# A change to a kernel

A Trainium2 kernel in raw Bass. Each change is traced through the code before it is run; then its result is given, and at the end why.

## The inputs

From the reference program:

~~~python
D_MODEL = 1024
BATCH = 1
SEQ = 512
DEPTH = 1
N_RET_HEADS = 8
RET_HEAD_DIM = D_MODEL // N_RET_HEADS
RET_WIDTH = N_RET_HEADS * RET_HEAD_DIM
RET_CHUNK = 128
ROPE_BASE = 10000.0
CONV_WIDTH = D_MODEL
CONV_GROUPS = 8
CONV_K = 3
FFN_HIDDEN = -(-8 * D_MODEL // (3 * 256)) * 256
EPS = 1e-6
N_MOD = 6
IN_SPLITS = [RET_WIDTH, RET_WIDTH, RET_WIDTH, RET_WIDTH,
             CONV_WIDTH, CONV_WIDTH, CONV_WIDTH,
             D_MODEL, D_MODEL]
IN_COLS = sum(IN_SPLITS)
N_DIFF_HEADS = 4
DIFF_HEAD_DIM = 64
DIFF_V_DIM = 2 * DIFF_HEAD_DIM
DIFF_WIDTH = N_DIFF_HEADS * DIFF_V_DIM
N_MLSTM_HEADS = 4
MLSTM_QK_DIM = 64
MLSTM_V_DIM = 128
MLSTM_WIDTH = N_MLSTM_HEADS * MLSTM_V_DIM
MIX_WIDTH = DIFF_WIDTH + MLSTM_WIDTH
CONV_WIDTH_2 = 4
CHUNK = 64
Q_BLOCK = 128
D_FF = 4 * D_MODEL
ROPE_THETA = 10000.0
IN_WIDTH = sum(IN_SIZES)
IN_OFFSETS = tuple(int(o) for o in np.cumsum(IN_SIZES)[:-1])
CONV_CH = 2 * N_MLSTM_HEADS * MLSTM_QK_DIM
_drawn_inputs = setup_inputs
def setup_inputs(seed=0):
    out = dict(first_inputs(seed))
    for name, value in second_inputs(seed + 1).items():
        if name != "x":
            out[name + "_2"] = value
    return out
def setup_inputs(seed=0):
    import zlib
    import numpy as np
    out = dict(_drawn_inputs(seed))
    spreads = {}
    factors = {'norm_mix_g': 8.0,
     'norm_ffn_g': 64.0,
     'conv_b_2': 8.0,
     'b_igate_2': 64.0,
     'lambda_k2_2': 6.128,
     'ret_w_out': 3.312}
    for name, (base, spread) in spreads.items():
        noise = np.random.default_rng([zlib.crc32(name.encode()), seed]).standard_normal(out[name].shape)
        drawn = base * np.exp(spread * noise) if base else spread * noise
        out[name] = __import__('jax').numpy.asarray(drawn.astype(out[name].dtype))
    for name, factor in factors.items():
        out[name] = (out[name] * factor).astype(out[name].dtype)
    return out
~~~

## The kernel

This version passes the check below. Parts that the changes do not touch are left out, as marked.

~~~python
from contextlib import ExitStack
import numpy as np
import concourse.bass as bass
from concourse import mybir
F32 = mybir.dt.float32
F32R = mybir.dt.float32r
ALU = mybir.AluOpType
ACT = mybir.ActivationFunctionType
AX = mybir.AxisListType
P = 128
D = 1024
S = 512
KC = D // P
NB = S // P
UC = 256
BUFS = 2
EPS = 1e-6
HEAD = 128
DQK = 64
BIG = 1e30
TRI = [512, 384, 256, 128]
TRI_AT = [0, 512, 896, 1152]
U_CONV = 0
U_COUT = 12
U_RET = 20
U_GA = 36
U_ROUT = 40
U_MIX = 44
U_FFN = 48
# ... lines 30 to 34 left out
U_MLP = 99
U_END = 131
X_H1, X_CV, X_RET, X_MRG, X_H2, X_HID, X_H3, X_O, X_H4, X_HID2 = 0, 4, 8, 12, 16, 20, 31, 35, 43, 47
C_ID, C_MS, C_MQ, C_COS2, C_SIN2, C_INVF = 0, 128, 256, 384, 896, 1408
C_ALL = C_INVF + 1
# ... lines 40 to 45 left out
Z_ALL = 9232
QAT = [0, 128, 384, 768]
LAMBDA_INIT = 0.2
def done(u):
    return u + 1 + BUFS
def free(u):
    return u + 1
class Steps:
    def __init__(self, eng, sem):
        self.eng, self.sem, self.n, self.at = eng, sem, 0, 0
    def link(self, ins):
        self.n += 1
        ins.then_inc(self.sem, 1)
        self.eng.wait_ge(self.sem, self.at + self.n)
    def loop(self, start, end, per):
        return _StepLoop(self, start, end, per)
class _StepLoop:
    def __init__(self, steps, start, end, per):
        self.s, self.start, self.end, self.per = steps, start, end, per
        self.ctx = ExitStack()
    def __enter__(self):
        i = self.ctx.enter_context(self.s.eng.Fori(self.start, self.end))
        self.was, self.n0 = self.s.at, self.s.n
        self.s.at = self.was + (i - self.start) * self.per if self.start else self.was + i * self.per
        return i
    def __exit__(self, *e):
        r = self.ctx.__exit__(*e)
        if e[0] is None:
            assert self.s.n - self.n0 == self.per, (self.s.n - self.n0, self.per)
            self.s.at = self.was
            self.s.n = self.n0 + self.per * (self.end - self.start)
        return r
def program(nc, t_in, out):
    ctx = ExitStack()
    with ctx:
        def sb(name, shape, dt=F32, c=ctx):
            return c.enter_context(nc.sbuf_tensor(name, shape, dt))
        X = sb("x_res", [P, KC, S])
# ... lines 84 to 98 left out
        sqp = sb("sqp", [P, 2, S])
        rstd = sb("rstd", [P, S])
        tmp = sb("tmp", [P, 2, S])
        rope1 = sb("rope1", [P, 2, S])
        em2 = sb("em2", [P, S])
        pm_2 = sb("pm_2", [P, TRI[2]])
        Z = sb("work", [P, Z_ALL])
# ... lines 106 to 112 left out
        G = ctx.enter_context(nc.psum_tensor("gemm_ps", [P, 4, S], F32))
        T = ctx.enter_context(nc.psum_tensor("tail_ps", [P, 4, S], F32))
        sems = {}
        def sm(name):
            if name not in sems:
                sems[name] = ctx.enter_context(nc.semaphore(name))
            return sems[name]
# ... lines 120 to 125 left out
        def zv(a, n, w):
            return Z[:, a:a + n * w].rearrange("p (n w) -> p n w", n=n)
# ... lines 128 to 131 left out
        FIRST_SLOTS = 6
        def ada_first(t):
            k = t % FIRST_SLOTS
            return att[:, 2048 * k:2048 * (k + 1)] if k < 4 else ada[:, k - 4]
        qq, kk, sw, gg = zv(0, 2, S), zv(1024, 2, S), zv(3072, 2, S), zv(4096, 2, S)
        vv = zv(2048, NB, UC)
# ... lines 138 to 150 left out
        small_rope = sqp[:, 1]
        xr = acc
        pr = [[att[:, 1280 * (2 * k + c):1280 * (2 * k + c + 1)] for c in range(2)] for k in range(2)]
        pt, dsq, drs = att[:, 5120:6400], att[:, 6400:6400 + S], att[:, 6400 + S:6400 + 2 * S]
# ... lines 155 to 164 left out
        def sel(h):
            return ident[0:4, h:h + 1].to_broadcast([4, P])
# ... lines 167 to 169 left out
        POOL_SQ = {k: (1, k in (4, 16, 20, 24)) for k in (4, 5, 6, 16, 17, 18, 20, 21, 22, 24, 25, 26)}
        POOL_SQ.update({k: (k % 2, k < 10) for k in range(8, 14)})
        POOL_SQ = {k: POOL_SQ[k] for k in sorted(POOL_SQ)}
        def bc2(ap):
            return ap.unsqueeze(1).to_broadcast([P, 2, S])
        def ps(p):
            return G[:, 2 * p:2 * p + 2, :]
        def sq_buf(k):
            return sqp[:, :, :] if k % 2 == 0 else (u_cv if k < 4 else spare)
        def w(name):
            return t_in[name][0].rearrange("(t p) n -> p t n", p=P)
        S_BANK = [(0, 0), (1, 0), (2, 0), (1, 384)]
        Q_BANK = [(1, 384), (2, 0), (1, 0), (0, 0)]
        def turned(h, b):
            q, at = S_BANK[b]
            if h == 3:
                return T[:, q, at:at + TRI[b]]
            return (T[:, 3, 0:S], G[:, 3, 0:TRI[1]], T[:, 3, 0:TRI[2]], G[:, 3, TRI[1]:S])[b]
        def pv_bank(h):
            return G[:, 3] if h < 3 else T[:, 3]
        def var_bank(h):
            return T[:, 3] if h < 3 else T[:, 0]
        block = ctx.enter_context(nc.Block())
        @block.sync
        def _(sp):
            def at(n):
                return n if isinstance(n, int) else sp.snap(n)
            def load(u, p, src, kc=KC):
                sp.wait_ge(sm("lo_split"), free(u))
                sp.sem_inc(sm("loads"), 1)
                sp.dma_start(raw[:, p, 0:kc], src).then_inc(sm(f"raw_in{p}"), 16)
            def pair(name, n):
                return w(name)[:, :, bass.ds(at(n), UC)]
# ... lines 203 to 212 left out
            def load_ada_first(t):
                if t >= FIRST_SLOTS:
                    sp.wait_ge(sm("ada_used"), done(t - FIRST_SLOTS))
                sp.dma_start(ada_first(t), t_in["ada_w"][0][t * P:(t + 1) * P, 0:2048])\
                    .then_inc(sm(f"ada_first{t % FIRST_SLOTS}"), 16)
            def load_ada(a, p, third, t):
                src = t_in["ada_w"][0][bass.ds(at(t * P), P), third * 2048:(third + 1) * 2048]
                sp.wait_ge(sm("ada_used"), free(a))
                sp.sem_inc(sm("loads"), 1)
                sp.dma_start(ada[:, p], src).then_inc(sm(f"ada_in{p}"), 16)
# ... lines 223 to 240 left out
            with sp.Fori(0, 2) as i:
                for k in range(6):
                    if k < 5:
                        col = (6144, 5120, 4096)[(k + 1) % 3] + (k + 1) // 3 * UC
                        load(U_CONV + 6 * i + k + 1, (k + 1) % 2, pair("w_in", col + i * 2 * UC))
                    else:
                        load(U_CONV + 6 * i + 6, 0, pair("w_in", 6144 + 2 * UC + i * (8192 - 6144 - 2 * UC)))
                    if k < 4:
# ... lines 249 to 269 left out
                with sp.Fori(0, 2) as i:
                    for m in range(2):
                        load(ph + 2 * i + m, m, pair(name, col + (2 * i + m) * UC))
            def ffn_loads(u, base, pairs, kc):
                with sp.Fori(0, pairs) as i:
                    load(u + 2 * i, 0, pair("ffn_w_gate", base * P + i * UC))
                    load(u + 2 * i + 1, 1, pair("ffn_w_up", base * P + i * UC))
                with sp.Fori(0, 2) as i:
                    for m in range(2):
                        src = t_in["ffn_w_down"][0][bass.ds(at(base * P), kc * P), bass.ds(at(i * 2 * UC + m * UC), UC)]
                        load(u + 2 * pairs + 2 * i + m, m, src.rearrange("(t p) n -> p t n", p=P), kc)
            with sp.Fori(0, 2) as g:
                ffn_loads(U_FFN + 12 * g, g * 8, 4, 8)
            ffn_loads(U_FFN + 24, 16, 3, 6)
            for k, kind in enumerate(IN2):
                u = U_IN2 + k
                if kind == "gates":
                    sp.wait_ge(sm("lo_split"), free(u))
                    src = w("w_in_2")[:, :, 3072:3080].rearrange("p t (g c) -> p t g c", g=2)
                    for g in range(2):
                        sp.dma_start(raw[:, u % 2, :, 32 * g:32 * g + 4], src[:, :, g, :])\
                            .then_inc(sm("gate_w_in" if g else f"raw_in{u % 2}"), 16)
                else:
                    load(u, u % 2, pair("w_in_2", IN2_COL[kind]))
            for m in range(4):
                load(U_OUT2 + m, (U_OUT2 + m) % 2, pair("w_out_2", m * UC))
            with sp.Fori(0, 4) as g:
                for m in range(8):
                    u = U_MLP + 8 * g + m
                    p = (U_MLP + m) % 2
                    if m < 4:
                        load(u, p, pair("w_up_2", g * D + m * UC))
                    else:
                        src = t_in["w_down_2"][0][bass.ds(at(g * D), D), (m - 4) * UC:(m - 3) * UC]
                        load(u, p, src.rearrange("(t p) n -> p t n", p=P))
            ov = out[0].rearrange("(b p) d -> p b d", p=P)
            for j in range(4):
                sp.wait_ge(sm("out_ready"), j + 1)
                sp.dma_start(ov[:, :, j * UC:(j + 1) * UC], out_tok[:, :, j * UC:(j + 1) * UC])\
                    .then_inc(sm("out_sent"), 16)
            sp.wait_ge(sm("out_sent"), 64)
        @block.gpsimd
        def _(pool):
            TWO_PI = 2 * np.pi
            parts, rest = [], TWO_PI
            for k in range(3):
                q = 2.0 ** (np.floor(np.log2(rest)) - 7)
                parts.append(float(np.floor(rest / q) * q))
                rest -= parts[-1]
            parts.append(float(np.float32(rest)))
            ROUND = 1.5 * 2.0 ** 23
            step = Steps(pool, sm("pool_step"))
            step.link(pool.memset(u_pad[:, :, 0:2], 0.0))
            step.link(pool.memset(ones[:, :], 1.0))
            pool.sem_inc(sm("pads"), 1)
            ang, n, prod = rope1[:, 0], rope1[:, 1], small_rope
            pool.wait_ge(sm("pos_in"), 16)
            pool.wait_ge(sm("con_in"), 16)
            pool.wait_ge(sm("sq_used"), 4)
            step.link(pool.tensor_copy(ang, rope1[:, 1].bitcast(mybir.dt.int32)))
            step.link(pool.tensor_scalar(ang, ang, con[:, C_INVF:C_INVF + 1], None, ALU.mult))
            for turn in range(2):
                step.link(pool.tensor_scalar(n, ang, float(1 / TWO_PI), ROUND, ALU.mult, ALU.add))
                step.link(pool.tensor_scalar(n, n, -ROUND, None, ALU.add))
                for part in parts:
                    step.link(pool.tensor_scalar(prod, n, part, None, ALU.mult))
                    step.link(pool.tensor_tensor(ang, ang, prod, ALU.subtract))
            step.link(pool.tensor_scalar(n, ang, float(np.pi / 2), -TWO_PI, ALU.is_gt, ALU.mult))
            step.link(pool.tensor_tensor(n, n, ang, ALU.add))
            step.link(pool.tensor_scalar(n, n, float(np.pi / 2), 3.1415925, ALU.add, ALU.min))
            step.link(pool.tensor_scalar(n, n, -3.1415925, None, ALU.max))
            step.link(pool.tensor_scalar(ang, ang, 3.1415925, -3.1415925, ALU.min, ALU.max))
            pool.sem_inc(sm("angles"), 1)
            for k in POOL_SQ:
                if k == 16:
                    pool.wait_ge(sm("rstd_ready"), 3)
                    pool.wait_ge(sm("x_split"), X_H3 + 4)
                    for j in range(4):
                        xp = X[:, 2 * j:2 * j + 2]
                        step.link(pool.tensor_tensor(xp, xp, bc2(rope1[:, 0]), ALU.mult))
                        for c in (2 * j, 2 * j + 1):
                            ins = pool.tensor_scalar(X[:, c], X[:, c], col1[:, 64 + c:65 + c], None, ALU.mult)
                        ins.then_inc(sm("x_block1"), 1)
                        pool.wait_ge(sm("x_block1"), j + 1)
                pool.wait_ge(sm("sq_ready"), k + 1)
                s, (o, first) = sq_buf(k), POOL_SQ[k]
                if first:
                    pool.tensor_tensor(sq_sum[o], s[:, 0], s[:, 1], ALU.add).then_inc(sm("sq_used"), 1)
                else:
                    step.link(pool.tensor_tensor(sq_sum[o], sq_sum[o], s[:, 0], ALU.add))
                    pool.tensor_tensor(sq_sum[o], sq_sum[o], s[:, 1], ALU.add).then_inc(sm("sq_used"), 1)
                pool.wait_ge(sm("sq_used"), k + 1)
        @block.scalar
        def _(act):
            step = Steps(act, sm("act_step"))
            a = act.activation
            def hi(u, p):
                act.wait_ge(sm(f"raw_in{p}"), 8 * u - 8 * p + 16)
                act.wait_ge(sm("unit_done"), free(u))
                a(w_hi[:, p], raw[:, p], ACT.Copy).then_inc(sm("hi_split"), 1)
            def split_hi(dst, src, scale=1.0):
                return a(dst, src, ACT.Copy, scale=scale).then_inc(sm("x_hi"), 1)
            def rms(n_sq, bank, dst=rstd, width=D, ready="rstd_ready"):
                act.wait_ge(sm("sq_used"), n_sq)
                step.link(a(dst[:, :], T[:, bank], ACT.Ln, scale=1.0 / width, bias=EPS))
                a(dst[:, :], dst[:, :], ACT.Exp, scale=-0.5).then_inc(sm(ready), 1)
            def squares(k, src):
                if k >= 2:
                    act.wait_ge(sm("sq_used"), k - 1)
                a(sq_buf(k), src, ACT.Square).then_inc(sm("sq_ready"), 1)
            act.wait_ge(sm("col1_ready"), 1)
            a(cs[:, :], col1[:, 96:104], ACT.Silu).then_inc(sm("cs_ready"), 1)
            for t in range(KC):
                act.wait_ge(sm("x_t"), t + 1)
                a(X[:, t], G[:, t % 4], ACT.Copy).then_inc(sm("x_ready"), 1)
            for j in range(4):
                act.wait_ge(sm("x_ready"), 2 * j + 2)
                squares(j, X[:, 2 * j:2 * j + 2])
            rms(4, 1)
            hi(0, 0)
            act.wait_ge(sm("xr_ready"), 4)
            for j in range(4):
                act.wait_ge(sm("gs_ready"), j + 1)
                for c in (2 * j, 2 * j + 1):
                    ins = a(h_hi[:, c], xr[:, c], ACT.Identity, scale=gs[:, c:c + 1], bias=mod[:, c:c + 1])
                ins.then_inc(sm("x_hi"), 1)
            with act.Fori(0, 2) as i:
# ... lines 397 to 424 left out
            with step.loop(0, 4, 1) as i:
                u = U_RET + 4 * i
                for m in range(2):
# ... lines 428 to 430 left out
                    if m == 0:
                        act.wait_ge(sm("evac"), free(u) + 1)
                    else:
                        act.wait_ge(sm("rotated"), 2 * i + 1)
                    a(sw[64:128], G[0:64, 2 * m:2 * m + 2], ACT.Copy)
# ... lines 436 to 473 left out
            def ffn_up(u, pairs, xb):
                with act.Fori(0, pairs) as i:
                    hi(u + 2 * i + 1, 1)
                    act.wait_ge(sm("unit_done"), done(u + 2 * i))
                    act.wait_ge(sm("evac"), free(u + 2 * i) + 1)
                    a(gate, ps(0), ACT.Silu).then_inc(sm("gate_ready"), 1)
                    hi(u + 2 * i + 2, 0)
                    act.wait_ge(sm("evac"), done(u + 2 * i + 1))
                    split_hi(ga_hi[:, bass.ds(2 * i, 2), :], tmp[:, :, :])
# ... lines 483 to 508 left out
            act.wait_ge(sm("sq2_ready"), 1)
            step.link(a(rstd[:, :], rstd[:, :], ACT.Ln, scale=1.0 / D, bias=EPS))
            a(rstd[:, :], rstd[:, :], ACT.Exp, scale=-0.5).then_inc(sm("rstd2_ready"), 1)
            act.wait_ge(sm("lam_dots"), 1)
            a(lam_row[:, 2:4], lam_row[:, 0:2], ACT.Exp).then_inc(sm("lam_exp"), 1)
# ... lines 514 to 578 left out
            def softmax_exp(h, c):
                bank = T if c == 0 else G
                act.wait_ge(sm("nmax"), 2 * h + c + 1)
                for b in range(NB):
                    wd = P * (b + 1)
                    q, at = Q_BANK[b]
                    k = slice(4 * c + b, 4 * c + b + 1)
                    ins = a(pr[h % 2][c][:, QAT[b]:QAT[b] + wd], bank[:, q, at:at + wd], ACT.Exp, scale=DQK ** -0.5,
                            bias=nmax[h % 2][:, k], accum_out=sums[h % 2][:, k])
                ins.then_inc(sm("p_ready"), 1)
            def turned_copy(h, blocks):
                for b in blocks:
                    ins = a(pt[:, TRI_AT[b]:TRI_AT[b] + TRI[b]], turned(h, b), ACT.Copy)
                ins.then_inc(sm("pt_ready"), 1)
# ... lines 593 to 625 left out
            def mlp_up(u):
                for m in range(4):
                    p = (U_MLP + m) % 2
                    hi(u + m + 1, 1 - p)
                    if isinstance(u, int) and u == U_MLP and m == 0:
                        rms(24, 1)
                    act.wait_ge(sm("evac"), done(u + m))
                    a(ga_hi[:, 2 * m:2 * m + 2], tmp[:, :, :], ACT.Square).then_inc(sm("x_hi"), 1)
            def mlp(u):
                mlp_up(u)
                for m in range(4):
                    hi(u + 5 + m, (U_MLP + m + 1) % 2)
            mlp(U_MLP)
            with act.Fori(1, 3) as g:
                mlp(U_MLP + 8 * g)
            mlp_up(U_MLP + 24)
            for j in range(4):
                u = U_MLP + 28 + j
                if u + 1 < U_END:
                    hi(u + 1, (u + 1) % 2)
                act.wait_ge(sm("evac"), done(u))
                squares(24 + j, acc[:, 2 * j:2 * j + 2])
            rms(28, 0)
            for j in range(4):
                act.wait_ge(sm("out_turned"), j + 1)
                a(out_tok[:, :, j * UC:(j + 1) * UC],
                  G[:, 2 * (j % 2):2 * (j % 2) + 2].rearrange("p a (b c) -> p (a b) c", b=2), ACT.Copy)\
                    .then_inc(sm("out_ready"), 1)
        @block.vector
        def _(dve):
            step = Steps(dve, sm("dve_step"))
            tt, ts, stt, cp = dve.tensor_tensor, dve.tensor_scalar, dve.scalar_tensor_tensor, dve.tensor_copy
            for name in ("lo_split", "unit_done", "evac", "ada_used", "scores_used"):
                dve.sem_inc(sm(name), BUFS)
            def lo(u, p):
                dve.wait_ge(sm("hi_split"), u + 1)
                tt(w_lo[:, p], raw[:, p], w_hi[:, p].bitcast(F32), ALU.subtract).then_inc(sm("lo_split"), 1)
            def evacuated(u):
                dve.wait_ge(sm("evac"), done(u - 1))
                dve.sem_inc(sm("evac"), 1)
            def split_lo(k, dst, src, hi_part):
                dve.wait_ge(sm("x_hi"), k + 1)
                tt(dst, src, hi_part.bitcast(F32), ALU.subtract).then_inc(sm("x_split"), 1)
                dve.wait_ge(sm("x_split"), k + 1)
            def ada_add(a, p, t):
                dve.wait_ge(sm(f"ada_in{p}"), 8 * (a - KC) - 8 * p + 16)
                stt(ada_sum, ada[:, p], cs[:, bass.ds(t, 1)], ada_sum, ALU.mult, ALU.add).then_inc(sm("ada_used"), 1)
                dve.wait_ge(sm("ada_used"), done(a))
            def ada_cols(third):
                dve.wait_ge(sm("mod_done"), third)
                step.link(tt(mod[:, 16 * third:16 * third + 16], T[:, 0, 0:16],
                             col1[:, 16 * third:16 * third + 16], ALU.add))
            dve.wait_ge(sm("turned1"), 1)
            cp(col1[:, :], T[:, 0, 0:N1]).then_inc(sm("col1_ready"), 1)
            step.link(dve.memset(ada_sum, 0.0))
            dve.wait_ge(sm("cs_ready"), 1)
            for t in range(KC):
                dve.wait_ge(sm(f"ada_first{t % FIRST_SLOTS}"), 16 * (t // FIRST_SLOTS) + 16)
                stt(ada_sum, ada_first(t), cs[:, t:t + 1], ada_sum, ALU.mult, ALU.add).then_inc(sm("ada_used"), 1)
                dve.wait_ge(sm("ada_used"), done(t))
                if t >= 4:
                    j = t - 4
                    dve.wait_ge(sm("rstd_ready"), 1)
                    dve.wait_ge(sm("x_ready"), 8)
                    tt(xr[:, 2 * j:2 * j + 2], X[:, 2 * j:2 * j + 2], bc2(rstd[:, :]), ALU.mult)\
                        .then_inc(sm("xr_ready"), 1)
            dve.wait_ge(sm("xr_ready"), 4)
            dve.wait_ge(sm("turned2"), 1)
            cp(col2[:, :], T[:, 2, 0:N2]).then_inc(sm("col2_ready"), 1)
            dve.wait_ge(sm("col2_ready"), 1)
            tt(gain12, col1[:, 64:72], col2[:, 0:8], ALU.mult).then_inc(sm("gain12_ready"), 1)
            dve.wait_ge(sm("gain12_ready"), 1)
            lo(0, 0)
            for j in range(5):
                if j < 4:
                    dve.wait_ge(sm("mod1_part"), j + 1)
                    for k in (2 * j, 8 + 2 * j):
                        ins = tt(mod[:, k:k + 2], T[:, j, k:k + 2], col1[:, k:k + 2], ALU.add)
                    step.link(ins)
                    k = slice(2 * j, 2 * j + 2)
                    stt(gs[:, k], mod[:, 8 + 2 * j:10 + 2 * j], 1.0, col1[:, 48 + 2 * j:50 + 2 * j], ALU.add, ALU.mult)\
                        .then_inc(sm("gs_ready"), 1)
                    dve.wait_ge(sm("gs_ready"), j + 1)
                    for n in range(2):
                        c = 2 * j + n
                        ins = ts(norm_tmp[j % 2][:, n], xr[:, c], gs[:, c:c + 1], mod[:, c:c + 1], ALU.mult, ALU.add)
                    ins.then_inc(sm("x32"), 1)
                if j >= 1:
                    c = slice(2 * j - 2, 2 * j)
                    dve.wait_ge(sm("x32"), j)
                    split_lo(X_H1 + j - 1, h_lo[:, c], norm_tmp[(j - 1) % 2], h_hi[:, c])
            step.link(dve.memset(ada_sum, 0.0))
            with step.loop(0, 2, 4) as i:
                for jj in range(2):
                    for m in range(3):
                        k = 3 * jj + m
                        u = U_CONV + 6 * i + k
                        j = 2 * i + jj
                        p = k % 2
                        lo(u + 1, 1 - p)
                        dve.wait_ge(sm("unit_done"), done(u))
                        if m == 0:
                            cp(u_cv, ps(p)).then_inc(sm("evac"), 1)
                        elif m == 1:
                            if k == 1:
                                dve.wait_ge(sm("pads"), 1)
                            dve.wait_ge(sm("evac"), done(u - 1))
                            tt(u_pad[:, :, 2:2 + S], ps(p), u_cv, ALU.mult).then_inc(sm("evac"), 1)
                            dve.wait_ge(sm("evac"), done(u))
                            dve.wait_ge(sm("conv0"), j + 1)
                            for tap in (1, 2):
                                for n in range(2):
                                    ins = stt(cv[:, n], u_pad[:, n, tap:tap + S],
                                              col1[:, bass.ds(72 + 8 * tap + 2 * j + n, 1)], cv[:, n],
                                              ALU.mult, ALU.add)
                                step.link(ins)
                        else:
                            tt(cv, ps(p), cv, ALU.mult).then_inc(sm("evac"), 1)
                            dve.wait_ge(sm("evac"), done(u))
                            split_lo(X_CV + j, ga_lo[:, bass.ds(2 * j, 2), :], cv, ga_hi[:, bass.ds(2 * j, 2), :])
                        if k < 4:
                            ada_add(8 + 4 * i + k, k % 2, 4 * i + k)
            dve.wait_ge(sm("mod_done"), 1)
            step.link(dve.memset(ada_sum, 0.0))
            ada_cols(1)
            with dve.Fori(0, 4) as i:
                u = U_COUT + 2 * i
                lo(u + 1, 1)
                ada_add(16 + 2 * i, 0, 2 * i)
                dve.wait_ge(sm("gb_ready"), i + 1)
                evacuated(u)
                lo(u + 2, 0)
                ada_add(17 + 2 * i, 1, 2 * i + 1)
                dve.wait_ge(sm("unit_done"), done(u + 1))
                tt(acc[:, bass.ds(2 * i, 2), :], ps(1), tmp[:, :, :], ALU.mult).then_inc(sm("evac"), 1)
            ada_cols(2)
            step.link(stt(gs[:, 8:16], mod[:, 32:40], 1.0, col1[:, 56:64], ALU.add, ALU.mult))
            dve.wait_ge(sm("rope_ready"), 1)
            lo(U_RET + 1, 1)
            with step.loop(0, 4, 5) as i:
                u = U_RET + 4 * i
                for m, dst in ((0, qq), (1, kk)):
                    if m == 1:
                        lo(u + 2, 0)
                    dve.wait_ge(sm("swapped"), 2 * i + m + 1)
                    tt(dst, ps(m), bc2(rope1[:, 0]), ALU.mult).then_inc(sm("evac"), 1)
                    step.link(tt(sw, sw, bc2(rope1[:, 1]), ALU.mult))
                    dve.wait_ge(sm("evac"), done(u + m))
                    tt(dst, dst, sw, ALU.add).then_inc(sm("rotated"), 1)
                lo(u + 3, 1)
                def decayed(h):
                    dve.wait_ge(sm("scores"), 2 * i + h + 1)
                    for b in range(NB):
                        bank, at = S_BANK[b]
                        ins = tt(pp[h][:, TRI_AT[b]:TRI_AT[b] + TRI[b]], T[:, bank, at:at + TRI[b]],
                                 decay[:, h, 0:TRI[b]], ALU.mult)
                    ins.then_inc(sm("scores_used"), 1)
# ... lines 783 to 790 left out
                decayed(1)
                lo(u + 4, 0)
                dve.wait_ge(sm("g_ready"), i + 1)
                evacuated(u + 3)
                lo(u + 5, 1)
                dve.wait_ge(sm("y_rstd"), i + 1)
                step.link(tt(tmp[:, :, :], T[:, 2:4], sw, ALU.mult))
# ... lines 798 to 800 left out
            with dve.Fori(0, 2) as i:
                for m in range(2):
                    dve.wait_ge(sm("ga_ready"), 2 * i + m + 1)
                    evacuated(U_GA + 2 * i + m)
                    lo(U_GA + 2 * i + m + 2, m)
            with dve.Fori(0, 2) as i:
                for m in range(2):
# ... lines 808 to 814 left out
                    split_lo(X_MRG + 2 * i + m, h_lo[:, c, :], tmp[:, :, :], h_hi[:, c, :])
                    lo(u + 2, m)
            def add_pair(u, j, p, gain):
                dve.wait_ge(sm("unit_done"), done(u))
                for n in range(2):
                    c = bass.ds(2 * j + n, 1) if not isinstance(j, int) else slice(2 * j + n, 2 * j + n + 1)
                    gcol = mod[:, bass.ds(gain + 2 * j + n, 1)]
                    ins = stt(X[:, c, :][:, 0], G[:, 2 * p + n], gcol, X[:, c, :][:, 0], ALU.mult, ALU.add)
                ins.then_inc(sm("evac"), 1)
            for j in range(4):
                u = U_MIX + j
                if j >= 1:
                    lo(u + 1, (u + 1) % 2)
                add_pair(u, j, u % 2, 16)
                dve.wait_ge(sm("evac"), done(u))
                for c in (2 * j, 2 * j + 1):
                    ins = ts(xg[:, c], X[:, c], gs[:, 8 + c:9 + c], None, ALU.mult)
                step.link(ins)
            dve.wait_ge(sm("rstd_ready"), 2)
            for j in range(5):
                if j < 4:
                    tt(norm_tmp[j % 2], xg[:, 2 * j:2 * j + 2], bc2(rstd[:, :]), ALU.mult).then_inc(sm("x32"), 1)
                if j >= 1:
                    dve.wait_ge(sm("x32"), 4 + j)
# ... lines 839 to 845 left out
            def ffn_up(u, pairs, xk, gk):
                with dve.Fori(0, pairs) as i:
                    lo(u + 2 * i + 1, 1)
                    dve.wait_ge(sm("gate_ready"), gk + i + 1)
                    evacuated(u + 2 * i)
                    lo(u + 2 * i + 2, 0)
                    dve.wait_ge(sm("unit_done"), done(u + 2 * i + 1))
                    tt(tmp[:, :, :], ps(1), gate, ALU.mult).then_inc(sm("evac"), 1)
                    dve.wait_ge(sm("evac"), done(u + 2 * i + 1))
                    split_lo(xk + i, ga_lo[:, bass.ds(2 * i, 2), :], tmp[:, :, :], ga_hi[:, bass.ds(2 * i, 2), :])
            with dve.Fori(0, 2) as g:
                u = U_FFN + 12 * g
                ffn_up(u, 4, X_HID + 4 * g, 4 * g)
                with dve.Fori(0, 2) as i:
                    for m in range(2):
                        v = u + 8 + 2 * i + m
                        lo(v + 1, 1 - m)
                        add_pair(v, 2 * i + m, m, 40)
            ffn_up(U_FFN + 24, 3, X_HID + 8, 8)
            def scaled_lo(k, dst, hi_part, gain, j):
                dve.wait_ge(sm("x_hi"), k + 1)
                for n in range(2):
                    c = 2 * j + n
                    ins = stt(dst[:, c], X[:, c], gain[:, c:c + 1], hi_part[:, c].bitcast(F32), ALU.mult, ALU.subtract)
                ins.then_inc(sm("x_split"), 1)
                dve.wait_ge(sm("x_split"), k + 1)
            for j in range(4):
                u = U_FFN + 30 + j
                lo(u + 1, (u + 1) % 2)
                add_pair(u, j, u % 2, 40)
                dve.wait_ge(sm("evac"), done(u))
# ... lines 877 to 881 left out
            dve.tensor_reduce(lam_row[:, 0:2], lr[:, 256:384].rearrange("p (a b) -> p a b", a=2), AX.X, ALU.add)\
                .then_inc(sm("lam_dots"), 1)
            lo(U_IN2 + 1, 1)
            lo(U_IN2 + 2, 0)
            r1 = rope1[:, 0]
            dve.wait_ge(sm("rstd_ready"), 3)
            step.link(tt(rstd[:, :], r1, r1, ALU.mult))
            tt(rstd[:, :], rstd[:, :], T[:, 1], ALU.mult).then_inc(sm("sq2_ready"), 1)
            dve.wait_ge(sm("rstd2_ready"), 1)
            tt(rstd[:, :], rstd[:, :], r1, ALU.mult).then_inc(sm("r12_ready"), 1)
            dve.wait_ge(sm("r12_ready"), 1)
            def evac2(k):
                u, kind = U_IN2 + k, IN2[k]
                p = u % 2
                if kind[:2] in ("dq", "dk"):
                    n = ("dq0", "dk0", "dq1", "dk1").index(kind)
                    dst = (q2, k2)[n % 2][:, 2 * (n // 2):2 * (n // 2) + 2]
                    dve.wait_ge(sm("swapped2"), n + 1)
                    tt(dst, ps(p), bc2(cos2), ALU.mult).then_inc(sm("evac"), 1)
                    step.link(tt(sqp[:, :, :], sqp[:, :, :], bc2(sin2), ALU.mult))
                    dve.wait_ge(sm("evac"), done(u))
                    tt(dst, dst, sqp[:, :, :], ALU.add).then_inc(sm("rotated2"), 1)
                elif kind[1] == "v":
                    dst, n = (vd if kind[0] == "d" else vm), int(kind[2])
                    dve.wait_ge(sm("unit_done"), done(u))
                    if kind == "mv0":
# ... lines 908 to 913 left out
                elif kind in ("mq", "mk"):
# ... lines 915 to 917 left out
                    if i == 1:
                        dve.wait_ge(sm("mconv"), 1)
                    tt(m_pad[:, :, 3:3 + S], ps(p), bc2(rstd[:, :]), ALU.mult).then_inc(sm("evac"), 1)
                    dve.wait_ge(sm("evac"), done(u))
                    dve.wait_ge(sm("mconv0"), i + 1)
# ... lines 923 to 930 left out
                elif kind == "gates":
                    dve.wait_ge(sm("unit_done"), done(u))
                    tt(i_row, G[0:4, 2 * p], rstd[0:4, :], ALU.mult)
                    tt(f_row, G[32:36, 2 * p], rstd[32:36, :], ALU.mult).then_inc(sm("evac"), 1)
                else:
                    n = int(kind[2])
                    dve.wait_ge(sm("unit_done"), done(u))
                    tt(mo[:, 2 * n:2 * n + 2], ps(p), bc2(rstd[:, :]), ALU.mult).then_inc(sm("evac"), 1)
            for k in range(5):
                u = U_IN2 + k
                if k == 1:
                    lo(u + 2, (u + 2) % 2)
                if k >= 3:
                    lo(u + 1, (u + 1) % 2)
                if k == 0:
                    dve.memset(m_pad[:, :, 0:3], 0.0).then_inc(sm("mpads"), 1)
# ... lines 947 to 951 left out
                elif k == 4:
                    step.link(tt(cos2, cos2, rstd[:, :], ALU.mult))
                    step.link(tt(sin2, sin2, rstd[:, :], ALU.mult))
                elif k == 3:
                    dve.wait_ge(sm("evac"), done(U_IN2 + 2))
# ... lines 957 to 978 left out
            for h in range(4):
# ... lines 980 to 983 left out
                evac2(k - 1)
                lo(U_IN2 + k + 1, (k + 1) % 2)
                dve.wait_ge(sm("dm_ready"), h + 1)
                dve.wait_ge(sm("mscores"), h + 1)
# ... lines 988 to 991 left out
                evac2(k)
                lo(U_IN2 + k + 2, k % 2)
                dve.wait_ge(sm("msq_ready"), h + 1)
                step.link(stt(em2[:, :], em2[:, :], 1e24, nmd, ALU.min, ALU.max))
# ... lines 996 to 1004 left out
            evac2(12)
            lo(U_OUT2 + 1, (U_OUT2 + 1) % 2)
            def row_max(h, c):
                bank = T if c == 0 else G
                dve.wait_ge(sm("dscores"), 2 * h + c + 1)
                for b in range(NB):
# ... lines 1011 to 1050 left out
            for j in range(4):
                u = U_OUT2 + j
                if j >= 1:
                    lo(u + 1, (u + 1) % 2)
                dve.wait_ge(sm("unit_done"), done(u))
                cp(acc[:, 2 * j:2 * j + 2], ps(u % 2)).then_inc(sm("evac"), 1)
            dve.wait_ge(sm("rstd_ready"), 4)
            dve.wait_ge(sm("x_block1"), 4)
            for j in range(5):
                if j < 4:
                    step.link(tt(tmp[:, :, :], acc[:, 2 * j:2 * j + 2], bc2(rstd[:, :]), ALU.mult))
                    for n in range(2):
                        c = 2 * j + n
# ... lines 1064 to 1068 left out
            def mlp_up(u, xk):
                for m in range(4):
                    p = (U_MLP + m) % 2
                    lo(u + m + 1, 1 - p)
                    dve.wait_ge(sm("unit_done"), done(u + m))
                    dve.wait_ge(sm("rstd_ready"), 5)
                    stt(tmp[:, :, :], ps(p), 0.0, bc2(rstd[:, :]), ALU.max, ALU.mult).then_inc(sm("evac"), 1)
                    dve.wait_ge(sm("evac"), done(u + m))
                    step.link(tt(gate, tmp[:, :, :], tmp[:, :, :], ALU.mult))
                    split_lo(xk + m, ga_lo[:, 2 * m:2 * m + 2], gate, ga_hi[:, 2 * m:2 * m + 2])
            def mlp_down(u, m, first=False):
                dve.wait_ge(sm("unit_done"), done(u))
                if first:
                    cp(acc[:, 2 * m:2 * m + 2], ps((U_MLP + m) % 2)).then_inc(sm("evac"), 1)
                    return
                tt(acc[:, 2 * m:2 * m + 2], ps((U_MLP + m) % 2), acc[:, 2 * m:2 * m + 2], ALU.add)\
                    .then_inc(sm("evac"), 1)
            def mlp(u, xk, first=False):
                mlp_up(u, xk)
                for m in range(4):
                    lo(u + 5 + m, (U_MLP + m + 1) % 2)
                    mlp_down(u + 4 + m, m, first)
            mlp(U_MLP, X_HID2, True)
# ... lines 1092 to 1094 left out
            for m in range(4):
                u = U_MLP + 28 + m
                if u + 1 < U_END:
                    lo(u + 1, (u + 1) % 2)
                mlp_down(u, m)
            dve.wait_ge(sm("rstd_ready"), 6)
            for j in range(4):
                t = acc[:, 2 * j:2 * j + 2]
                step.link(tt(t, t, bc2(rstd[:, :]), ALU.mult))
                for n in range(2):
                    c = 2 * j + n
# ... lines 1106 to 1108 left out
        def _(pe):
            mm = pe.matmul
            def begin(u, first=False):
                pe.wait_ge(sm("lo_split"), done(u))
                pe.wait_ge(sm("evac"), free(u))
            def unit(u, p, xh, xl, kc=KC, xk=None, order=None):
                begin(u)
                order = order or list(range(kc))
                for a, t in enumerate(order):
                    if xk is not None and a % 2 == 0:
                        pe.wait_ge(sm("x_split"), xk + a // 2 + 1)
                    for n in range(2):
                        c = slice(n * P, (n + 1) * P)
                        for q, (wt, x) in enumerate(((w_hi, xh), (w_hi, xl), (w_lo, xh))):
                            ins = mm(G[:, 2 * p + n], wt[:, p, t, c], x[:, t], start=(a == 0 and q == 0),
                                     stop=(a == kc - 1 and q == 2))
                ins.then_inc(sm("unit_done"), 1)
            def value_block(p, b, xh, xl):
                o = G[:, 2 * p + b // 2, (b % 2) * UC:(b % 2 + 1) * UC]
                for t in range(KC):
                    for q, (x, wt) in enumerate(((xh, w_hi), (xl, w_hi), (xh, w_lo))):
                        ins = mm(o, x[:, t, b * P:(b + 1) * P], wt[:, p, t, :], start=(t == 0 and q == 0),
                                 stop=(t == KC - 1 and q == 2))
                return ins
            def stats(k, bank, first, last):
                pe.wait_ge(sm("sq_ready"), k + 1)
                for n in range(2):
                    ins = mm(T[:, bank], ones[:, :], sq_buf(k)[:, n], start=(first and n == 0), stop=(last and n == 1),
                             skip_group_check=True)
                ins.then_inc(sm("sq_used"), 1)
            def chunk_sum(n_sq, bank, o):
                pe.wait_ge(sm("sq_used"), n_sq)
                mm(T[:, bank], ones[:, :], sq_sum[o], start=True, stop=False, skip_group_check=True)
            def causal_sum(o, vals, at, probs):
                for b in range(NB):
                    ins = mm(o[:, P * b:S], vals[:, b, at:at + P], probs[b],
                             start=(b == 0), stop=(b == NB - 1), skip_group_check=True)
                return ins
            def mod_cols(third):
                for k in range(16):
                    ins = mm(T[:, 0, k:k + 1], ada_sum[:, k * P:(k + 1) * P], ones[:, 0:1], start=True, stop=True)
                ins.then_inc(sm("mod_done"), 1)
            pe.wait_ge(sm("par_in"), 16 * (len(PAR1) + 1))
            pe.transpose(T[:, 0, 0:N1], prow1, ident[0:N1, 0:N1]).then_inc(sm("turned1"), 1)
            pe.wait_ge(sm("x_in"), 16)
            for t in range(KC):
                if t >= 4:
                    pe.wait_ge(sm("x_ready"), t - 3)
                for b in range(NB):
                    ins = pe.transpose(G[:, t % 4, b * P:(b + 1) * P], xin[:, b, t * P:(t + 1) * P], ident)
                ins.then_inc(sm("x_t"), 1)
            pe.wait_ge(sm("pads"), 1)
            for j in range(4):
                stats(j, 1, j == 0, j == 3)
            pe.wait_ge(sm("x_ready"), 8)
            pe.wait_ge(sm("par2_in"), 16 * (len(PAR2) + 6))
            pe.transpose(T[:, 2, 0:N2], prow2, ident[0:N2, 0:N2]).then_inc(sm("turned2"), 1)
            pe.wait_ge(sm("ada_used"), done(7))
            pe.wait_ge(sm("col2_ready"), 1)
            for j in range(4):
                for k in (2 * j, 2 * j + 1, 8 + 2 * j, 9 + 2 * j):
                    ins = mm(T[:, j, k:k + 1], ada_sum[:, k * P:(k + 1) * P], ones[:, 0:1], start=True, stop=True)
                ins.then_inc(sm("mod1_part"), 1)
            with pe.Fori(0, 2) as i:
                for k in range(6):
                    unit(U_CONV + 6 * i + k, k % 2, h_hi, h_lo, xk=X_H1 if k == 0 else None)
            pe.wait_ge(sm("ada_used"), done(15))
            mod_cols(1)
            with pe.Fori(0, 4) as i:
                unit(U_COUT + 2 * i, 0, h_hi, h_lo)
                pe.wait_ge(sm("x_split"), X_CV + 4)
                unit(U_COUT + 2 * i + 1, 1, ga_hi, ga_lo)
            pe.wait_ge(sm("ada_used"), done(23))
            mod_cols(2)
            with pe.Fori(0, 4) as i:
                u = U_RET + 4 * i
                unit(u, 0, h_hi, h_lo)
                unit(u + 1, 1, h_hi, h_lo)
                def scores(h):
                    for b in range(NB):
                        bank, at = S_BANK[b]
                        ins = mm(T[:, bank, at:at + TRI[b]], kk[:, h, b * P:(b + 1) * P], qq[:, h, b * P:S],
                                 start=True, stop=True)
                    ins.then_inc(sm("scores"), 1)
                begin(u + 2)
                for b in range(3):
                    value_block(0, b, h_hi, h_lo)
                pe.wait_ge(sm("rotated"), 2 * i + 2)
                scores(0)
                value_block(0, 3, h_hi, h_lo).then_inc(sm("unit_done"), 1)
                pe.wait_ge(sm("scores_used"), 2 * i + 3)
                scores(1)
                def g_tile(n):
                    for t in range(KC):
                        for q, (wt, x) in enumerate(((w_hi, h_hi), (w_hi, h_lo), (w_lo, h_hi))):
                            ins = mm(G[:, 2 + n], wt[:, 1, t, n * P:(n + 1) * P], x[:, t], start=(t == 0 and q == 0),
                                     stop=(t == KC - 1 and q == 2))
                    return ins
                begin(u + 3)
                g_tile(0)
                pe.wait_ge(sm("scores_used"), 2 * i + 4)
                pe.wait_ge(sm("evac"), done(u + 2))
                for h in range(2):
                    causal_sum(T[:, 2 + h], vv, h * P, pp_blocks[h]).then_inc(sm("pv_done"), 1)
                g_tile(1).then_inc(sm("unit_done"), 1)
                pe.wait_ge(sm("ysq_ready"), i + 1)
                for h in range(2):
                    ins = mm(T[:, h], ones[:, :], sqp[:, h], start=True, stop=True)
                ins.then_inc(sm("var_done"), 1)
            with pe.Fori(0, 2) as i:
                for m in range(2):
                    unit(U_GA + 2 * i + m, m, h_hi, h_lo)
            pe.wait_ge(sm("x_split"), X_RET + 4)
            with pe.Fori(0, 2) as i:
                for m in range(2):
                    unit(U_ROUT + 2 * i + m, m, ga_hi, ga_lo)
            for j in range(4):
                u = U_MIX + j
                unit(u, u % 2, h_hi, h_lo, xk=X_MRG if j == 0 else None)
            chunk_sum(7, 0, 1)
            stats(7, 0, False, True)
            def ffn(u, pairs):
                with pe.Fori(0, pairs) as i:
                    unit(u + 2 * i, 0, h_hi, h_lo, xk=X_H2)
                    unit(u + 2 * i + 1, 1, h_hi, h_lo)
            with pe.Fori(0, 2) as g:
                u = U_FFN + 12 * g
                ffn(u, 4)
                for m in range(4):
                    unit(u + 8 + m, m % 2, ga_hi, ga_lo, xk=X_HID + 4 * g if m == 0 else None)
            ffn(U_FFN + 24, 3)
            for j in range(4):
                u = U_FFN + 30 + j
                unit(u, u % 2, ga_hi, ga_lo, kc=6, xk=X_HID + 8 if j == 0 else None)
            def part(k, n):
                u = U_IN2 + k
# ... lines 1245 to 1247 left out
                if IN2[k][1] == "v":
                    for b in (2 * n, 2 * n + 1):
                        ins = value_block(p, b, h_hi, h_lo)
                else:
                    for t in range(KC):
                        if k == 0 and t % 2 == 0:
# ... lines 1254 to 1269 left out
            for b in range(NB):
                ins = mm(T[:, 2, b:b + 1], rstd[0:1, b * P:(b + 1) * P], ones[0:1, 0:1], start=True, stop=True)
            ins.then_inc(sm("r12_turned"), 1)
            part(3, 0)
# ... lines 1274 to 1309 left out
            def dscores(h, c):
                bank = T if c == 0 else G
                r = slice(DQK * c, DQK * c + DQK)
                for b in range(NB):
                    q, at = Q_BANK[b]
                    ins = mm(bank[:, q, at:at + P * (b + 1)], q2[r, h, b * P:(b + 1) * P], k2[r, h, 0:P * (b + 1)],
                             start=True, stop=True)
                ins.then_inc(sm("dscores"), 1)
            def turn(h, blocks):
                for kb in blocks:
                    for b in range(kb, NB):
                        ins = pe.transpose(turned(h, kb)[:, (b - kb) * P:(b - kb + 1) * P],
                                           pr[h % 2][0][:, QAT[b] + kb * P:QAT[b] + (kb + 1) * P], ident)
                ins.then_inc(sm("p_turned"), 1)
            def d_values(h):
                causal_sum(pv_bank(h), vd, h * P, [pt[:, TRI_AT[b]:TRI_AT[b] + TRI[b]] for b in range(NB)])\
                    .then_inc(sm("dpv_done"), 1)
            def d_norm(h):
                pe.wait_ge(sm("dsq_ready"), h + 1)
                mm(var_bank(h), ones[:, :], dsq, start=True, stop=True).then_inc(sm("dvar_done"), 1)
# ... lines 1330 to 1350 left out
            def out_chunks(u, first, chunks):
                p = u % 2
                for a, t in enumerate(chunks):
                    for n in range(2):
                        for q, (wt, x) in enumerate(((w_hi, ga_hi), (w_hi, ga_lo), (w_lo, ga_hi))):
                            ins = mm(G[:, 2 * p + n], wt[:, p, t, n * P:(n + 1) * P], x[:, t],
                                     start=(first and a == 0 and q == 0), stop=(chunks[-1] == 3 and t == 3 and q == 2),
                                     skip_group_check=True)
                return ins
# ... lines 1360 to 1383 left out
            def mlp_group(u, first=False):
                for m in range(4):
                    unit(u + m, (U_MLP + m) % 2, h2_hi, h2_lo, xk=X_H4 if first and m == 0 else None)
                    if first and m == 0:
                        chunk_sum(23, 1, 1)
                        stats(23, 1, False, True)
            def mlp(u, xk, first=False):
                mlp_group(u, first)
                for m in range(4):
                    unit(u + 4 + m, (U_MLP + m) % 2, ga_hi, ga_lo, xk=xk if m == 0 else None)
            mlp(U_MLP, X_HID2, True)
            with pe.Fori(1, 3) as g:
                mlp(U_MLP + 8 * g, X_HID2 + 4 * g)
            mlp_group(U_MLP + 24)
            for j in range(4):
                u = U_MLP + 28 + j
                unit(u, u % 2, ga_hi, ga_lo, xk=X_HID2 + 12 if j == 0 else None)
            chunk_sum(27, 0, 1)
            stats(27, 0, False, True)
# ... lines 1403 to 1412 left out
_INS = ["x", "c", "positions", "ada_w", "ada_b", "norm_mix_g", "w_in", "conv_w", "ret_w_out", "conv_w_out",
# ... lines 1414 to 1435 left out
def kernel(**inputs):
# ... lines 1437 to 1442 left out
    for name, a in data.items():
        arrays[f"in_{name}_dram"] = a
        args[name] = nc.dram_tensor(f"in_{name}_dram", a.shape, mybir.dt.from_np(a.dtype), kind="ExternalInput").ap()
    out = nc.dram_tensor("out_0_dram", (1, S, D), F32, kind="ExternalOutput").ap()
# ... lines 1447 to 1450 left out
~~~

## The check

Each version is built for the chip and then run in the instruction-level simulator with its race detector on. The run must end, and the outputs must be finite and agree with the reference within bounds. A version can fail by a data race, a semaphore race, a deadlock, NaN or inf, wrong values, a read of memory that it has not written, or a refusal by the build. The simulator fills memory that was never written with NaN and refuses most reads of bytes that still belong to an earlier tile.

## Change 1, to the kernel above

~~~diff
--- before.py
+++ after.py
@@ -322,6 +322,11 @@
             step.link(pool.memset(u_pad[:, :, 0:2], 0.0))
             step.link(pool.memset(ones[:, :], 1.0))
             pool.sem_inc(sm("pads"), 1)
+            pool.wait_ge(sm("rstd_ready"), 1)
+            pool.wait_ge(sm("x_ready"), 8)
+            for j in range(4):
+                pool.tensor_tensor(xr[:, 2 * j:2 * j + 2], X[:, 2 * j:2 * j + 2], bc2(rstd[:, :]), ALU.mult)\
+                    .then_inc(sm("xr_ready"), 1)
             ang, n, prod = rope1[:, 0], rope1[:, 1], small_rope
             pool.wait_ge(sm("pos_in"), 16)
             pool.wait_ge(sm("con_in"), 16)
@@ -683,19 +688,12 @@
                 dve.wait_ge(sm(f"ada_first{t % FIRST_SLOTS}"), 16 * (t // FIRST_SLOTS) + 16)
                 stt(ada_sum, ada_first(t), cs[:, t:t + 1], ada_sum, ALU.mult, ALU.add).then_inc(sm("ada_used"), 1)
                 dve.wait_ge(sm("ada_used"), done(t))
-                if t >= 4:
-                    j = t - 4
-                    dve.wait_ge(sm("rstd_ready"), 1)
-                    dve.wait_ge(sm("x_ready"), 8)
-                    tt(xr[:, 2 * j:2 * j + 2], X[:, 2 * j:2 * j + 2], bc2(rstd[:, :]), ALU.mult)\
-                        .then_inc(sm("xr_ready"), 1)
-            dve.wait_ge(sm("xr_ready"), 4)
             dve.wait_ge(sm("turned2"), 1)
             cp(col2[:, :], T[:, 2, 0:N2]).then_inc(sm("col2_ready"), 1)
             dve.wait_ge(sm("col2_ready"), 1)
             tt(gain12, col1[:, 64:72], col2[:, 0:8], ALU.mult).then_inc(sm("gain12_ready"), 1)
             dve.wait_ge(sm("gain12_ready"), 1)
-            lo(0, 0)
+            dve.wait_ge(sm("xr_ready"), 4)
             for j in range(5):
                 if j < 4:
                     dve.wait_ge(sm("mod1_part"), j + 1)
@@ -710,7 +708,9 @@
                         c = 2 * j + n
                         ins = ts(norm_tmp[j % 2][:, n], xr[:, c], gs[:, c:c + 1], mod[:, c:c + 1], ALU.mult, ALU.add)
                     ins.then_inc(sm("x32"), 1)
-                if j >= 1:
+                if j == 0:
+                    lo(0, 0)
+                else:
                     c = slice(2 * j - 2, 2 * j)
                     dve.wait_ge(sm("x32"), j)
                     split_lo(X_H1 + j - 1, h_lo[:, c], norm_tmp[(j - 1) % 2], h_hi[:, c])
@@ -1165,6 +1165,7 @@
             pe.transpose(T[:, 2, 0:N2], prow2, ident[0:N2, 0:N2]).then_inc(sm("turned2"), 1)
             pe.wait_ge(sm("ada_used"), done(7))
             pe.wait_ge(sm("col2_ready"), 1)
+            pe.wait_ge(sm("rstd_ready"), 1)
             for j in range(4):
                 for k in (2 * j, 2 * j + 1, 8 + 2 * j, 9 + 2 * j):
                     ins = mm(T[:, j, k:k + 1], ada_sum[:, k * P:(k + 1) * P], ones[:, 0:1], start=True, stop=True)
~~~

### Trace

1. The diff, hunk by hunk.
 - Pool, after `pads`: adds waits on `rstd_ready` 1 and `x_ready` 8, then four `tensor_tensor` writes of `xr` (= `acc`) from `X` and `rstd`, each incrementing `xr_ready`.
 - Vector, ada loop: removes the same four writes, with the waits `rstd_ready` 1 and `x_ready` 8. The wait `xr_ready` 4 moves below `gain12_ready`.
 - Vector: `lo(0, 0)` moves from before the `for j in range(5)` loop to its j = 0 trip.
 - Tensor: adds the wait `rstd_ready` 1 before the `mod1_part` matmuls, which write T banks 0 to 3.

2. Operands of the new Pool instructions. `X`, `rstd` and `acc` are SBUF data, and PSUM is not involved, so the Trainium skill's PSUM page, which bars GpSimd from PSUM, is respected. Each call has shape [128, 2, 512] with `bc2(rstd[:, :])` as a zero-step broadcast. The same form with `bc2(rope1[:, 0])` is printed later on Pool at k = 16. The arithmetic is one fp32 product, as before. Slices 0:2, 2:4, 4:6 and 6:8 cover all eight chunks.

3. Are the inputs ready? `X[:, t]` is written by Scalar with one `x_ready` increment for each t, so 8 means all of it. `rstd` is written by Ln, linked, then Exp with `then_inc(sm(ready), 1)`, so count 1 means the Exp completed. No other writer of `rstd` can run early, because Scalar itself waits for `xr_ready` 4 after `rms(4, 1)` and before the later phases. Both inputs are ordered.

4. Can Pool's new waits close a cycle? Pool passes `pads` first, which releases the `stats` matmuls. Those need `sq_ready` from Scalar, which needs `x_ready`, the transposes and `col1_ready`. Then `sq_used` reaches 4 and `rms(4, 1)` runs. Nothing in that chain reads `angles` or `xr_ready`. Pool gets its counts, writes `xr`, then continues to `pos_in`, `con_in` and `sq_used` 4. The angle work is only later. Its consumer is in Scalar's omitted lines, but the printed Scalar code up to the conv loop waits only on items already produced. No cycle appears here.

5. Readers of `xr`. Vector waits `xr_ready` 4 before the j loop and Scalar waits `xr_ready` 4 before its h_hi activations. One engine makes all four increments, so 4 needs every one of them complete, whatever the order among the Q7 cores. That also covers the absence of a link between the four calls: they touch disjoint slices. Pool's following instruction writes `rope1[:, 0]`, which none of the four touch.

6. Later overwrites. `acc` is next written by Vector at `tt(acc[:, bass.ds(2 * i, 2), :], ...)` in the U_COUT loop. Vector has by then waited `xr_ready` 4 (Pool's writes) and `x_hi` 1 to 4 through `split_lo` (Scalar's reads of `xr`). `X` is first changed by `add_pair`, also behind Vector's wait. The write-after-read pairs on Pool's reads are therefore held.

7. Waits removed from Vector: what depended on them transitively? Formerly `ada_used` done(7) = 10 implied `rstd_ready` 1, because the wait sat at t = 4. Tensor used that to know Scalar's Ln had finished reading `T[:, 1]` before `mm(T[:, j, k:k + 1], ...)` at j = 1. Now `ada_used` can reach 10 before Scalar reads bank 1. Is bank 1 open to a race? The added `pe.wait_ge(sm("rstd_ready"), 1)` stands ahead of all four j trips and restores the order.

8. Other banks there. Bank 0 was read by `cp(col1...)`, which Vector completed before `ada_used` 10: the `cs_ready` wait follows `col1_ready`. Bank 2 was read by `cp(col2...)`, and Tensor waits `col2_ready`. Vector may now read bank 2 while Scalar reads bank 1; the Trainium skill's PSUM page says different banks run clean. During the j loop Vector reads bank j while Tensor writes bank j+1 or higher, as `mod1_part` j+1 is attached to the last matmul of bank j.

9. Loads released by `ada_used` no longer trail `x_ready`. `load_ada_first(6)` waits done(0) and (7) waits done(1), both ahead of the old wait at t = 4, so unchanged. The next, `load_ada(8, ...)`, writes `ada[:, 0]` after `ada_used` 9, that is t = 0..6 done; slot 4 (t = 4) lies there and is consumed. `ada[:, 1]` for a = 9 needs 10, and slot 5 is consumed. If the input staging `xin` shared bytes with `ada`, an early load would hit it. Its definition is left out, but ada slots 4 and 5 are already filled early by t = 4 and 5 with no wait, which happens before any x order, so such sharing is ruled out by printed lines.

10. Could `xr` now be written too early relative to another owner of `acc`? Formerly `xr[0:2]` followed t = 0..4 on Vector; now it may run before those. Were `acc` a view over att slots 2 or 3, this would race. The tile definitions are left out. `prow1` is consumed before `x_ready`, through `col1_ready`; `xin` is consumed before `x_ready` 8; `prow2` was unordered with `xr` even before. An overlap with `att`, `cs` or `ada_sum` would hurt. Printed uses speak against `cs` and `ada_sum`: both are read after the old `xr` writes while `xr` is live. For att columns 4096 to 8191 the printed lines leave a residue, with no line showing such an overlap.

11. `lo(0, 0)` moved. Does `mod1_part` 1 need it? Tensor's matmuls wait on `ada_used` 10, `col2_ready` and `rstd_ready`, none on `lo_split`. Sync's `load(1)` waits `lo_split` 2, met by the preset; `load(2)` waits 3, met after `lo(0, 0)`. Everything Tensor needed for j = 0 had to be satisfied before the old `lo(0, 0)` too (`turned2`, all ada_first loads), so no load behind `load(2)` is required. Tensor's `begin(0)` wants `lo_split` 3, delivered at j = 0, before it enters `unit(0)`.

12. Vector loop by hand. j = 0: mod, gs, `x32` 1, then `lo(0, 0)` waits `hi_split` 1, given by `hi(0, 0)` ahead of Scalar's `xr_ready` wait. j = 1: `x32` 2, wait `x32` 1, `split_lo` 0 with c = 0:2. j = 4: wait `x32` 4, `split_lo` 3. `if j == 0 ... else` equals the old `j >= 1`. Norm buffer j%2 is rewritten at j = 2 after `split_lo` 0 waited `x_split` 1.

13. Weighing. The riskiest new access is Pool's write of `xr` ahead of the ada accumulation; its inputs close by `pool.wait_ge(sm("x_ready"), 8)` and `rstd_ready`, its readers by `xr_ready` 4. The bank 1 hazard closes with the new Tensor wait. Only the unseen placement of `acc` leaves doubt. The forecast is that the version should pass.

Verdict before the run: it passes the check (chance of passing: 88 in 100).

### Result

The version passed the check.

## Why change 1 passed

A near version failed with a data race:

~~~text
PsumBankConflict: PSUM bank conflict (core 0): PE WRITE(tail_ps) and the earlier Activation READ(tail_ps) both use PSUM bank 5, partitions 0-31, and nothing orders them: the earlier instruction is Activation instruction #14 and engine PE is only synchronized with Activation instructions through #13.
Prior Instruction I-912 : ACT Activation wait:S[sq_used]>=4 out=[dt.float32@rstd_set:[[512, 128], [1, 512]]] in=[dt.float32@tail_ps_set+512:[[2048, 128], [1, 512]], 0.000001, 0.0009765625, 0] func=ActivationFunctionType.Ln  update:S[act_step]++1
[cut]
~~~

From that version to this one:

~~~diff
--- before.py
+++ after.py
@@ -1166,4 +1166,5 @@
             pe.wait_ge(sm("ada_used"), done(7))
             pe.wait_ge(sm("col2_ready"), 1)
+            pe.wait_ge(sm("rstd_ready"), 1)
             for j in range(4):
                 for k in (2 * j, 2 * j + 1, 8 + 2 * j, 9 + 2 * j):
~~~

The fragile place is PSUM bank `T[:, 1]`. Scalar reads it in `rms(4, 1)` with Ln, and Tensor overwrites part of it in the j = 1 trip of `mm(T[:, j, k:k + 1], ...)`. Before the change Vector waited on `rstd_ready` 1 at t = 4, after that trip's `ada_used` increment and ahead of its last three, those of t = 5 to 7. Tensor's wait on `ada_used` done(7) = 10 therefore also ordered it after the linked Ln and the Exp. The change moves that Vector wait to Pool, and `ada_used` no longer carries it. The added `pe.wait_ge(sm("rstd_ready"), 1)` restores the order directly.

The near version lacks only that line. Its message names a PE write and the Activation read I-912, the Ln with input `tail_ps_set+512`. Offset 512 is `T[:, 1]`, and with G declared before T that fits bank 5. Activation instructions through #13 are one Silu, eight copies and four squares; Tensor knows the last through `sq_ready` 4 in `stats`. Ln is #14.

The deciding rule is in the message and in the Trainium skill's PSUM page: two engines on one bank and quadrant must be ordered, even at different addresses.

The trace in hindsight. The forecast was right. Step 7 decided it: it found that `ada_used` 10 had implied `rstd_ready` 1 only through Vector's wait at t = 4, and that the new Tensor wait replaces this. The near run confirms that bank and that reader.

Recounted: `ada_used` 10 is preset 2 plus eight; 9 means t = 0 to 6; `load(2)` and `begin(0)` both need `lo_split` 3.

Step 10 rested on left-out definitions of `acc` and `att`, and step 4 on omitted Scalar lines. The pass settles in the simulator that no overlap or cycle there broke this version; the chip was not run.

To carry over. When a wait moves from one engine to another, list which other engines relied on it through a later semaphore, and check that each PSUM bank they overwrite is still ordered after its last reader.
